# A change to a kernel

A Trainium2 kernel in Tile for eight cores. Each change is traced through the code before it is run; then its result is given, and at the end why.

## The inputs

From the reference program:

~~~python
D_MODEL = 1024
BATCH = 1
SEQ = 2048
DEPTH = 1
CHUNK = 64
HEAD_DIM = 64
N_HEADS_SB = 4
N_HEADS_CH = 8
CONV_CH = 256
CONV_WIDTH = 3
N_PREV_CHUNKS = 8
BAND = (N_PREV_CHUNKS + 1) * CHUNK
REL_CLIP = 128
Q_BLOCK = 128
D_SB = N_HEADS_SB * HEAD_DIM
D_CH = N_HEADS_CH * HEAD_DIM
D_MIX = D_SB + D_CH + CONV_CH
D_IN = 3 * D_SB + 3 * D_CH + 3 * CONV_CH
N_OUT_GROUPS = D_MIX // HEAD_DIM
D_FF = ((8 * D_MODEL // 3 + 255) // 256) * 256
EPS = 1e-6
kernel_name = "hybrid_stickbreak_chunkattn_shortconv_block"
_drawn_inputs = setup_float32
def setup_float32(seed: int = 0) -> dict:
    key = jax.random.key(0)
    ks = jax.random.split(key, 14)
    f32 = jnp.float32
    def gain(k, n):
        return 1.0 + 0.02 * jax.random.normal(k, (DEPTH, n), f32)
    return {
        "x": jax.random.normal(ks[0], (BATCH, SEQ, D_MODEL), f32),
        "attn_norm_w": gain(ks[1], D_MODEL),
        "w_in": jax.random.normal(ks[2], (DEPTH, D_MODEL, D_IN), f32) * D_MODEL ** -0.5,
        "q_norm_w": gain(ks[3], HEAD_DIM),
        "k_norm_w": gain(ks[4], HEAD_DIM),
        "rel_bias": 0.1 * jax.random.normal(ks[5], (DEPTH, N_HEADS_CH, 2 * REL_CLIP + 1), f32),
        "conv_w": jax.random.normal(ks[6], (DEPTH, CONV_WIDTH, CONV_CH), f32) * CONV_WIDTH ** -0.5,
        "out_norm_w": gain(ks[7], D_MIX),
        "w_out": jax.random.normal(ks[8], (DEPTH, D_MIX, D_MODEL), f32) * D_MIX ** -0.5,
        "ffn_norm_w": gain(ks[9], D_MODEL),
        "w_gate": jax.random.normal(ks[10], (DEPTH, D_MODEL, D_FF), f32) * D_MODEL ** -0.5,
        "w_up": jax.random.normal(ks[11], (DEPTH, D_MODEL, D_FF), f32) * D_MODEL ** -0.5,
        "w_down": jax.random.normal(ks[12], (DEPTH, D_FF, D_MODEL), f32) * D_FF ** -0.5,
    }
def setup_float32(seed=0):
    import zlib
    import numpy as np
    out = dict(_drawn_inputs(seed))
    spreads = {}
    factors = {'q_norm_w': 4.525,
     'k_norm_w': 5.723,
     'out_norm_w': 3.726,
     'ffn_norm_w': 5.106,
     'rel_bias': 3.528}
    for name, (base, spread) in spreads.items():
        noise = np.random.default_rng([zlib.crc32(name.encode()), seed]).standard_normal(out[name].shape)
        drawn = base * np.exp(spread * noise) if base else spread * noise
        out[name] = __import__('jax').numpy.asarray(drawn.astype(out[name].dtype))
    for name, factor in factors.items():
        out[name] = (out[name] * factor).astype(out[name].dtype)
    return out
def setup_inputs():
    return {k: jnp.asarray(v).astype(jnp.bfloat16) for k, v in setup_float32(0).items()}
~~~

## The kernel

This version passes the check below. Parts that the changes do not touch are left out, as marked.

~~~python
from contextlib import ExitStack
import numpy as np
import concourse.bass as bass
import concourse.tile as tile
from concourse import mybir
BF = mybir.dt.bfloat16
FP = mybir.dt.float32
HF = mybir.dt.float16
AF = mybir.ActivationFunctionType
OP = mybir.AluOpType
AX = mybir.AxisListType
EPS = 1e-6
GROUPS = [list(range(8))]
NEG = -30000.0
def input_shard_spec():
    return {"rel_bias": (None, ("core_a", "core_b", "hbm"), None)}
def kernel(tc, ins, outs):
    nc = tc.nc
    out = outs[0]
    pid = nc.sync.partition_id()
    pidg = nc.gpsimd.partition_id()
    def dep(after, before):
        tc.add_manual_dep(
            after.ins, before.ins.name,
            mybir.DependencyInfo(mybir.DependencyClass.NoSync, mybir.DependencyReason.DATA),
            reason="order",
        )
    state = {"load": None, "phase": []}
    def act_phase(name):
        ld = nc.scalar.preload_act_table_set(name)
        for i in state["phase"]:
            dep(ld, i)
        state["load"] = ld
        state["phase"] = [ld]
    def act(*a, **k):
        i = nc.scalar.activation(*a, **k)
        dep(i, state["load"])
        state["phase"].append(i)
        return i
    with (
# ... lines 41 to 44 left out
        tc.tile_pool(name="dram", bufs=1, space=bass.MemoryType.DRAM) as dp,
        tc.psum_pool(name="ps", bufs=1) as pp,
        tc.manual_schedule(engines={mybir.EngineType.PE, mybir.EngineType.Activation, mybir.EngineType.DVE}),
    ):
        g = nc.gpsimd
        v = nc.vector
        mm = nc.tensor.matmul
        KQ, V0, VW = 384, 384, 132
        MSG = KQ + 2 * VW
        def et(name, dt=FP):
            return pp.tile([128, 512 if dt == FP else 1024], dt, name=name, tag="e", bufs=6)
        def wide(name):
            return pp.tile([128, 1024], FP, name=name, tag="o", bufs=1)
        def rows(a):
            return a.rearrange("(r p) -> r p", p=128)
        onw = ins["out_norm_w"]
        prm0 = cp.tile([8, 128], BF, name="prm0")
        prm = cp.tile([32, 128], BF, name="prm")
        prh = cp.tile([1, 128], BF, name="prh")
        rbrow = cp.tile([1, 384], BF, name="rbrow")
        rbt = cp.tile([1, 384], BF, name="rbt")
        ident = cp.tile([128, 128], BF, name="ident")
        identh = cp.tile([128, 128], HF, name="identh")
        zer = cp.tile([128, 512], BF, name="zer")
        v.memset(zer[:], 0.0)
        v.memset(prm[:], 0.0)
        v.memset(rbt[:], 0.0)
        nc.scalar.dma_start(out=prm0[:], in_=rows(ins["attn_norm_w"][0, :]))
        nc.scalar.dma_start(out=prm[8:16, :], in_=rows(ins["ffn_norm_w"][0, :]))
        nc.scalar.dma_start(out=prm[16:24, :], in_=rows(onw[0, :]))
        nc.scalar.dma_start(out=prm[24:30, :], in_=ins["conv_w"][0].rearrange("w (r p) -> (w r) p", p=128))
        act_phase("natural_log_exp_and_others")
        x = ins["x"]
        xr = ap.tile([128, 2, 1024], BF, name="xr")
        for t in range(2):
            nc.sync.dma_start(out=xr[:, t, :], in_=x[0, bass.ds(pid * 256 + t * 128, 128), :])
        table = np.zeros((8, 128, 8), np.float32)
        for c in range(8):
            table[c, :, 0] = 1.0 if c > 0 else 0.0
            table[c, :, 1] = float(c % 2)
            table[c, :, 2] = 1.0 - float(c % 2)
# ... lines 86 to 91 left out
        ct = cp.tile([128, 8], FP, name="ct")
        xh = kp.tile([128, 1024], BF, name="xh", tag="b2", bufs=4)
        g.memset(ident[:], 0.0)
        g.affine_select(out=ident[:], in_=ident[:], pattern=[[-1, 128]], compare_op=OP.not_equal, fill=1.0, base=0, channel_multiplier=1)
        v.tensor_copy(out=identh[:], in_=ident[:])
        g.dma_start(out=ct[:], in_=tab[bass.ds(pidg, 1), :, :].rearrange("c p n -> (c p) n"))
        g.dma_start(out=rbrow[0:1, 0:257], in_=ins["rel_bias"][0, 0:1, :])
        g.dma_start(out=xh[0:2, :], in_=x[0, bass.ds((pidg * 256 + 2046) % 2048, 2), :])
        g.dma_start(out=prm[30:31, 0:64], in_=ins["q_norm_w"][0:1, :])
        g.dma_start(out=prm[30:31, 64:128], in_=ins["k_norm_w"][0:1, :])
        w_in = ins["w_in"][0].rearrange("(k p) n -> p k n", p=128)
        wi = {}
        def w8(shape, name):
            return wp.tile(shape, BF, name=name, tag="w8", bufs=9)
        def ldw(*parts):
            t = w8([128, 8, 512], "wi")
            o = 0
            for a, n in parts:
                nc.sync.dma_start(out=t[:, :, o:o + n], in_=w_in[:, :, a:a + n])
                for q in range(0, n, 64):
                    wi[a + q] = (t, o + q)
                o += n
        def wcol(k, c0, n):
            t, o = wi[c0]
            return t[:, k, o:o + n]
# ... lines 117 to 124 left out
        anti = cp.tile([128, 128], BF, name="anti")
        blk = cp.tile([128, 128], BF, name="blk")
        wm65 = cp.tile([65, 128], BF, name="wm65")
        negT = cp.tile([128, 128], HF, name="negT")
        dmask = kp.tile([128, 128], FP, name="dmask", tag="b2", bufs=4)
        farm = cp.tile([128, 64], BF, name="farm")
        fark = cp.tile([128, 64], BF, name="fark")
        cw = cp.tile([128, 144], HF, name="cw")
        H = cp.tile([128, 256], BF, name="H")
        def sel(t, base, pat, cm, cmp, fill):
            g.affine_select(out=t[:], in_=t[:], pattern=pat, compare_op=cmp, fill=fill, base=base, channel_multiplier=cm)
# ... lines 136 to 141 left out
        srcA = ap.tile([128, 8, MSG], HF, name="srcA", tag="t8a", bufs=1)
        recvA = ap.tile([128, 8, MSG], HF, name="recvA", tag="t11", bufs=1)
        qa = ap.tile([128, 2048], HF, name="qa")
        ka = ap.tile([128, 2048], HF, name="ka")
        mp = ap.tile([128, 16, 65], BF, name="mp")
        mx = cp.tile([128, 16], FP, name="mx")
        mxd = cp.tile([128, 16], FP, name="mxd")
# ... lines 149 to 163 left out
        for t in range(2):
            v.memset(srcA[:, :, V0 + t * VW + 64:V0 + t * VW + 65], 1.0)
            v.memset(srcA[:, :, V0 + t * VW + 129:V0 + t * VW + 132], 0.0)
        g.memset(qa[64:128, :], 0.0)
        g.memset(ka[64:128, :], 0.0)
        g.memset(ka[64:65, :], 1.0)
        cols = cp.tile([128, 40], FP, name="cols")
        nw = cp.tile([128, 8], FP, name="nw")
        pw = et("pw")
        def warm(n, cnt=512):
            for _ in range(n):
                mm(pw[:, 0:cnt], lhsT=zer[:, 0:128], rhs=zer[:, 0:cnt], start=True, stop=True)
        warm(12)
        pt = et("pt", BF)
        nc.tensor.transpose(pt[:, 0:8], prm0[:, :], ident[0:8, 0:8])
        v.tensor_copy(out=nw[:], in_=pt[:, 0:8])
        xT = ap.tile([128, 8, 258], HF, name="xT", tag="t4a", bufs=1)
        def rms_rows(src, n, d, tag):
            junk = kp.tile([128, 1024], BF, name="junk", tag="b2", bufs=4)
            st = kp.tile([128, 4], FP, name="st" + tag, bufs=4)
            act(junk[0:n, 0:d], src, AF.Square, accum_out=st[0:n, 0:1])
            act(st[0:n, 1:2], st[0:n, 0:1], AF.Ln, bias=EPS, scale=1.0 / d)
            act(st[0:n, 2:3], st[0:n, 1:2], AF.Exp, scale=-0.5)
            return st[0:n, 2:3]
        def bcol(c0, n, m):
            return cols[:, c0:c0 + n].unsqueeze(2).to_broadcast([128, n, m])
        xss = []
        for t in range(2):
            r = rms_rows(xr[:, t, :], 128, 1024, "x")
            xs = kp.tile([128, 1024], HF, name="xs", tag="b2", bufs=4)
            v.tensor_scalar(out=xs[:], in0=xr[:, t, :], scalar1=r, scalar2=None, op0=OP.mult)
            xss.append(xs)
        for t in range(2):
            px = et("px", HF)
            for k in range(8):
                nc.tensor.transpose(px[:, k * 128:(k + 1) * 128], xss[t][:, k * 128:(k + 1) * 128], identh[:])
            warm(3)
            nk = 8 if t == 0 else 4
            v.tensor_tensor(out=xT[:, 0:nk, t * 128:(t + 1) * 128], in0=px[:, 0:nk * 128].rearrange("p (k n) -> p k n", k=nk),
                            in1=nw[:, 0:nk].unsqueeze(2).to_broadcast([128, nk, 128]), op=OP.mult)
            for k in range(nk, 8):
                act(xT[:, k, t * 128:(t + 1) * 128], px[:, k * 128:(k + 1) * 128], AF.Copy, scale=nw[:, k:k + 1])
        v.tensor_copy(out=srcA[64:128, :, 0:256].rearrange("p s (i c) -> p s i c", i=2),
                      in_=ct[64:128, 5:7].unsqueeze(1).unsqueeze(3).to_broadcast([64, 8, 2, 128]))
        rbc = cp.tile([1, 1], FP, name="rbc")
        v.tensor_copy(out=rbc[:], in_=rbrow[0:1, 256:257])
        v.tensor_scalar(out=rbt[0:1, 0:257], in0=rbrow[0:1, 0:257], scalar1=rbc[:, 0:1], scalar2=None, op0=OP.subtract)
        rbd = dp.tile([1, 384], BF, name="rbd")
        nc.sync.dma_start(out=rbd[:], in_=rbt[:])
        rbv = rbd[:]
        nc.sync.dma_start(out=H[:], in_=bass.AP(rbv.tensor, rbv.offset + 1, [[1, 128], [1, 256]]))
        def mm2(po_, lo, c0, c1):
            for k in range(8):
                for half_, cc_ in ((0, c0), (1, c1)):
                    mm(po_[half_ * 64:half_ * 64 + 64, lo:lo + 256], lhsT=wcol(k, cc_, 64), rhs=xT[:, k, 0:256], start=(k == 0), stop=(k == 7))
        def mm1(po_, lo, c0):
            for k in range(8):
                mm(po_[:, lo:lo + 256], lhsT=wcol(k, c0, 128), rhs=xT[:, k, 0:256], start=(k == 0), stop=(k == 7))
# ... lines 222 to 231 left out
        for e in range(2):
            dst = sA5[:, :, e, :, 256:384]
            src = pq[e * 64:e * 64 + 64].rearrange("p (i u c) -> p i u c", i=2, u=2)
            if e == 0:
                v.tensor_scalar(out=dst, in0=src, scalar1=0.125, scalar2=None, op0=OP.mult)
            else:
                act(dst, src, AF.Copy, scale=0.125)
        def exchange(recv, src, acquire=None):
            with tc.collective(replica_groups=GROUPS, shared_outs=[recv], sems=1) as cc:
                inc = cc.remote_dma_broadcast_einops(recv, src, remote_sem=cc.sems[0], rearrange="R p S c -> S p R c")
                cc.wait_inc(cc.sems[0], inc, acquire=[recv])
        exchange(recvA[:, :, 0:KQ], srcA[:, :, 0:KQ])
        ptc = et("ptc", BF)
        nc.tensor.transpose(ptc[:, 0:32], prm[:, :], ident[0:32, 0:32])
        v.tensor_copy(out=cols[:, 0:32], in_=ptc[:, 0:32])
        wqk = cp.tile([128, 1], FP, name="wqk")
        v.tensor_scalar(out=wqk[0:64, :], in0=cols[0:64, 30:31], scalar1=0.125, scalar2=None, op0=OP.mult)
        v.tensor_copy(out=wqk[64:128, :], in_=cols[64:128, 30:31])
        srcB = ap.tile([128, 8, 256], HF, name="srcB", tag="t4b", bufs=1)
        recvB = ap.tile([128, 8, 256], HF, name="recvB")
        pend = []
        def qk_norm():
            pb_, sq_, p_ = pend.pop(0)
            pm = et("pm")
            mm(pm[:], lhsT=blk[:], rhs=sq_[:], start=True, stop=True)
            rs = kp.tile([128, 512], FP, name="rs", tag="rs", bufs=2)
            act(rs[:], pm[:], AF.Ln, bias=EPS)
            act(rs[:], rs[:], AF.Exp, scale=-0.5)
            v.scalar_tensor_tensor(out=srcB[:, p_ * 2:p_ * 2 + 2, :].rearrange("p s c -> p (s c)"), in0=pb_[:],
                                   scalar=wqk[:, 0:1], in1=rs[:], op0=OP.mult, op1=OP.mult)
        for piece in range(4):
            pb = et("pb")
            for s in range(2):
                S = piece * 2 + s
                mm2(pb, s * 256, 768 + 64 * S, 1280 + 64 * S)
            sq = kp.tile([128, 512], BF, name="sq", tag="P", bufs=5)
# ... lines 268 to 271 left out
            if piece == 0:
                rh = rms_rows(xh[0:2, :], 2, 1024, "h")
                xhs = kp.tile([2, 1024], HF, name="xhs", tag="b2", bufs=4)
# ... lines 275 to 277 left out
        for t in range(2):
# ... lines 279 to 282 left out
            if t == 0:
# ... lines 284 to 286 left out
                Me = cp.tile([128, 128], HF, name="Me")
                Mo = cp.tile([128, 128], HF, name="Mo")
                Ne = cp.tile([128, 128], BF, name="Ne")
                No = cp.tile([128, 128], BF, name="No")
                v.tensor_scalar(out=Me[:], in0=dmask[:], scalar1=ct[:, 2:3], scalar2=ct[:, 1:2], op0=OP.mult, op1=OP.add)
                v.tensor_scalar(out=Mo[:], in0=dmask[:], scalar1=ct[:, 1:2], scalar2=None, op0=OP.mult)
                v.tensor_scalar(out=Ne[:], in0=Me[:], scalar1=1.0, scalar2=-NEG, op0=OP.subtract, op1=OP.mult)
                v.tensor_scalar(out=No[:], in0=Mo[:], scalar1=1.0, scalar2=-NEG, op0=OP.subtract, op1=OP.mult)
                MM, NM = (Me, Mo), (Ne, No)
            v.tensor_copy(out=vt[t][:, :, 0:64], in_=pc_[:].rearrange("p (s d) -> p s d", s=8))
        sbs = ExitStack()
        sbp = sbs.enter_context(tc.sbuf_pool(name="sb", bufs=1))
        pC = wide("pC")
        for b in range(2):
            mm(pC[:, b * 512:(b + 1) * 512], lhsT=zer[:, 0:128], rhs=zer[:], start=True, stop=False)
        def kA(kb):
            return recvA[:, kb // 2, (kb % 2) * 128:(kb % 2) * 128 + 128]
        def qA(lo_j, hi_j):
            return recvA[:, lo_j:hi_j, 256:384]
        sp = {}
        cpend = []
        def carry():
            kb, lo_j, hi_j = cpend.pop(0)
            mm(pC[:, lo_j * 128:hi_j * 128], lhsT=cw[:, 16 - kb:144 - kb], rhs=sp[kb][:, (lo_j - kb // 2) * 128:(hi_j - kb // 2) * 128],
               start=False, stop=(kb == 0))
        def sb1(kb, lo_j, hi_j):
            j0 = kb // 2
            n = (hi_j - lo_j) * 128
            pz = et("pz")
            mm(pz[:, 0:n], lhsT=kA(kb), rhs=qA(lo_j, hi_j), start=True, stop=True)
            if kb not in sp:
                sp[kb] = sbp.tile([128, (8 - j0) * 128], HF, name=f"sp{kb}")
            o = (lo_j - j0) * 128
            act(sp[kb][:, o:o + n], pz[:, 0:n], AF.Softplus)
            if lo_j == j0:
                v.tensor_tensor(out=sp[kb][:, 0:128], in0=sp[kb][:, 0:128], in1=MM[kb % 2][:], op=OP.mult)
            cpend.append((kb, lo_j, hi_j))
            if len(cpend) > 2:
                carry()
        pieces = []
        for kb in range(15, -1, -1):
            j0 = kb // 2
            if j0 < 4:
                pieces += [(kb, 4, 8), (kb, j0, 4)]
            else:
                pieces += [(kb, j0, 8)]
        def sbn(n):
            for _ in range(n):
                if pieces:
                    sb1(*pieces.pop(0))
        sbn(2)
        pvs = et("pvs")
        for t in range(2):
            for k in range(8):
                mm(pvs[:, t * 256:(t + 1) * 256], lhsT=xT[:, k, t * 128:(t + 1) * 128], rhs=wcol(k, 512, 256), start=(k == 0), stop=(k == 7))
            v.tensor_copy(out=vt[t][:, :, 65:129].rearrange("p (h u) d -> p h u d", u=2),
                          in_=pvs[:, t * 256:(t + 1) * 256].rearrange("p (h d) -> p h d", h=4).unsqueeze(2).to_broadcast([128, 4, 2, 64]))
            sbn(2)
        exchange(recvA[:, :, V0:MSG], srcA[:, :, V0:MSG])
        ph = et("ph", HF)
        for k in range(8):
            nc.tensor.transpose(ph[:, 2 * k:2 * k + 2], xhs[:, k * 128:(k + 1) * 128], identh[0:2, 0:2])
        pth = et("pth", BF)
        nc.tensor.transpose(pth[:, 0:1], prh[:, :], ident[0:1, 0:1])
        v.tensor_tensor(out=xT[:, :, 256:258], in0=ph[:, 0:16].rearrange("p (k n) -> p k n", k=8),
                        in1=nw[:].unsqueeze(2).to_broadcast([128, 8, 2]), op=OP.mult)
        v.tensor_copy(out=cols[:, 31:32], in_=pth[:, 0:1])
        v.tensor_tensor(out=cols[0:64, 32:33], in0=cols[0:64, 31:32], in1=ct[0:64, 2:3], op=OP.mult)
        v.tensor_tensor(out=cols[0:64, 33:34], in0=cols[0:64, 31:32], in1=ct[0:64, 1:2], op=OP.mult)
        v.tensor_tensor(out=cols[64:128, 34:35], in0=cols[64:128, 31:32], in1=ct[64:128, 4:5], op=OP.mult)
        v.tensor_tensor(out=cols[64:128, 35:36], in0=cols[64:128, 31:32], in1=ct[64:128, 3:4], op=OP.mult)
        yc = ap.tile([128, 2, 256], BF, name="yc")
        sqc = kp.tile([128, 512], BF, name="sqc", tag="sqc", bufs=1)
        ycf = kp.tile([128, 512], FP, name="ycf", tag="ycf", bufs=1)
        hcs = {}
        def conv1(c):
# ... lines 363 to 366 left out
            gc = kp.tile([128, 258], FP, name="gc", tag="b2", bufs=4)
            act(gc[:], pg[:, 0:258], AF.Copy)
            hc = kp.tile([128, 258], FP, name="hc", tag="hc", bufs=1)
            v.tensor_tensor(out=hc[:, 2:258], in0=px_[:, 0:256], in1=gc[:, 0:256], op=OP.mult)
            v.scalar_tensor_tensor(out=hc[:, 0:2], in0=px_[:, 256:258], scalar=ct[:, 0:1], in1=gc[:, 256:258], op0=OP.mult, op1=OP.mult)
            cv = kp.tile([128, 256], FP, name="cv", tag="cv", bufs=1)
# ... lines 373 to 376 left out
        def conv2(c):
            pgb = et("pgb")
            for k in range(8):
                mm(pgb[:, 0:256], lhsT=wcol(k, 2304 + c * 128, 128), rhs=xT[:, k, 0:256], start=(k == 0), stop=(k == 7))
            v.tensor_tensor(out=ycf[:, c * 256:(c + 1) * 256], in0=pgb[:, 0:256], in1=hcs[c][:], op=OP.mult)
            act(sqc[:, c * 256:(c + 1) * 256], ycf[:, c * 256:(c + 1) * 256], AF.Square)
        mrow = []
        dg = {}
        def rowneg():
            q0 = mrow.pop(0)
            pr = et("pr")
            for i in range(4):
                mm(pr[0:65, i * 128:(i + 1) * 128], lhsT=mp[:, q0 + i, :], rhs=ident[:], start=True, stop=True)
            act(qa[64:65, q0 * 128:q0 * 128 + 512], pr[64:65, :], AF.Copy)
        def ch1(t):
            if t % 4 == 0:
                dg["d"] = et("pD")
            pD = dg["d"]
            d0 = (t % 4) * 128
            lo = max(0, t - 4)
            off = 4 - (t - lo)
            qt = qa[:, t * 128:(t + 1) * 128]
            if t > 0:
                pS = et("pS")
                mm(pS[:, off * 128:512], lhsT=qt, rhs=ka[:, lo * 128:t * 128], start=True, stop=False)
                if t >= 4:
                    mm(pS[:, 0:64], lhsT=ident[:], rhs=farm[:], start=False, stop=False)
                mm(pS[:, 384:512], lhsT=H[:, 128:256], rhs=anti[:], start=False, stop=True)
            mm(pD[:, d0:d0 + 128], lhsT=qt, rhs=ka[:, t * 128:(t + 1) * 128], start=True, stop=False)
            mm(pD[:, d0:d0 + 128], lhsT=H[:, 0:128], rhs=anti[:], start=False, stop=True)
            if t > 0:
                v.tensor_reduce(out=mx[:, t:t + 1], in_=pS[:, off * 128:512], axis=AX.X, op=OP.max, negate=True)
            if t % 4 == 3:
                q0 = t - 3
                v.tensor_reduce(out=mxd[:, q0:q0 + 4], in_=pD[:].rearrange("p (i c) -> p i c", i=4), axis=AX.X, op=OP.max, negate=True)
                v.tensor_tensor(out=mp[:, q0:q0 + 4, 64:65], in0=mx[:, q0:q0 + 4].unsqueeze(2), in1=mxd[:, q0:q0 + 4].unsqueeze(2), op=OP.min)
                mrow.append(q0)
            elif t % 4 == 1 and mrow:
                rowneg()
# ... lines 416 to 429 left out
        wo = wp.tile([128, 8, 1024], BF, name="wo")
# ... lines 431 to 434 left out
        fw = []
        for f2 in range(11):
# ... lines 437 to 440 left out
            nc.sync.dma_start(out=t[:, :, 1, :], in_=wuv[:, :, f2 * 256:(f2 + 1) * 256])
            fw.append(t)
        wdv = ins["w_down"][0].rearrange("(k p) n -> p k n", p=128)
        wd = []
        for a in range(0, 22, 4):
            n = min(4, 22 - a)
            t = w8([128, 4, 1024], "wd")
            nc.sync.dma_start(out=t[:, 0:n, :], in_=wdv[:, a:a + n, :])
            wd.append(t)
        def split(b):
            cb = slice(b * 512, (b + 1) * 512)
            js = slice(b * 4, b * 4 + 4)
            tmp = kp.tile([128, 512], HF, name="ctmp", tag="P", bufs=5)
            act(recvA[64:80, js, 256:384], pC[64:80, cb].rearrange("p (j c) -> p j c", j=4), AF.Copy)
            act(tmp[96:112, :], pC[96:112, cb], AF.Copy)
            v.tensor_tensor(out=recvA[96:112, js, 256:384], in0=pC[96:112, cb].rearrange("p (j c) -> p j c", j=4),
                            in1=tmp[96:112, :].rearrange("p (j c) -> p j c", j=4), op=OP.subtract)
        srcC = ap.tile([128, 8, 256], BF, name="srcC", tag="t4a", bufs=1)
        recvC = ap.tile([128, 8, 256], BF, name="recvC")
        recvS = ap.tile([128, 8, 128], BF, name="recvS")
        srcS = ap.tile([128, 8, 128], BF, name="srcS")
        po = {}
        so = {}
        def chunk_item(gi, n_, kb, last):
            q0 = gi * 4
# ... lines 466 to 468 left out
            def front():
# ... lines 470 to 481 left out
                P = kp.tile([128, 512], HF, name="P", tag="P", bufs=5)
                act(P[:, 0:n], pT[:, 0:n], AF.Exp)
                return P
            def back(P):
                if n_ == 0:
                    po[gi] = et("po")
                mm(po[gi][0:65, c0:c0 + n], lhsT=recvA[:, kb // 2, V0 + (kb % 2) * VW:V0 + (kb % 2) * VW + 65], rhs=P[:, 0:n], start=(n_ == 0), stop=last)
                if last:
                    sqo = kp.tile([65, 512], BF, name="sqo", tag="sqo", bufs=2)
                    act(sqo[:], po[gi][0:65, :], AF.Square)
                    later.append([2, lambda: chunk_norm(gi, sqo)])
            return front, back
        def chunk_norm(gi, sqo):
            pmo = et("pmo")
            mm(pmo[:], lhsT=wm65[:], rhs=sqo[:], start=True, stop=True)
            rso = kp.tile([128, 512], FP, name="rso", tag="rs", bufs=2)
            act(rso[0:64, :], pmo[0:64, :], AF.Ln)
            act(rso[0:64, :], rso[0:64, :], AF.Exp, scale=-0.5)
            for e in range(2):
                v.scalar_tensor_tensor(out=srcC[e * 64:e * 64 + 64, gi * 2:gi * 2 + 2, :].rearrange("p s c -> p (s c)"), in0=po[gi][0:64, :],
                                       scalar=cols[0:64, 32 + e:33 + e], in1=rso[0:64, :], op0=OP.mult, op1=OP.mult)
            if gi == 3:
                exchange(recvC[:], srcC[:])
        def sb_item(kb, lo_j, hi_j):
            ob = lo_j * 128
            j0 = kb // 2
            ja = max(j0, lo_j)
            n = (hi_j - ja) * 128
            def front():
                pE = et("pE")
                mm(pE[:, 0:n], lhsT=kA(kb), rhs=qA(ja, hi_j), start=True, stop=False)
                if ja == j0:
                    mm(pE[:, 0:128], lhsT=ident[:], rhs=NM[kb % 2][:], start=False, stop=False)
                mm(pE[:, 0:n], lhsT=negT[:], rhs=sp[kb][:, (ja - j0) * 128:(hi_j - j0) * 128], start=False, stop=True)
                W = kp.tile([128, 512], HF, name="W", tag="P", bufs=5)
                act(W[:, 0:n], pE[:, 0:n], AF.Exp)
                return W
            def back(W):
                if "o" not in so:
                    so["o"] = wide("oS")
                oS = so["o"]
                if kb == 2 * hi_j - 1:
                    mm(oS[:, ob:ob + 512], lhsT=zer[:, 0:128], rhs=zer[:], start=True, stop=False)
                vb = V0 + (kb % 2) * VW + 1
                mm(oS[:, ja * 128:hi_j * 128], lhsT=recvA[:, kb // 2, vb:vb + 128], rhs=W[:, 0:n], start=False, stop=(kb == 0))
                if kb == 0:
                    b = lo_j // 4
                    cb = slice(b * 512, (b + 1) * 512)
                    sqs = kp.tile([128, 512], BF, name="sqs", tag="sqo", bufs=2)
                    act(sqs[:], oS[:, cb], AF.Square)
                    later.append([2, lambda: sb_norm(b, cb, sqs)])
            return front, back
        def sb_norm(b, cb, sqs):
            pms = et("pms")
            mm(pms[:], lhsT=blk[:], rhs=sqs[:], start=True, stop=True)
            rss = kp.tile([128, 512], FP, name="rss", tag="rs", bufs=2)
            act(rss[64:128, :], pms[64:128, :], AF.Ln, bias=EPS)
            act(rss[64:128, :], rss[64:128, :], AF.Exp, scale=-0.5)
            for e in range(2):
                v.scalar_tensor_tensor(out=srcS[e * 64:e * 64 + 64, b * 4:b * 4 + 4].rearrange("p s c -> p (s c)"), in0=so["o"][64:128, cb],
                                       scalar=cols[64:128, 34 + e:35 + e], in1=rss[64:128, :], op0=OP.mult, op1=OP.mult)
        def conv_norm():
            pmc = et("pmc")
            mm(pmc[:], lhsT=blk[:], rhs=sqc[:], start=True, stop=True)
            rsc = kp.tile([128, 512], FP, name="rsc", tag="rs", bufs=2)
            act(rsc[:], pmc[:], AF.Ln, bias=EPS)
            act(rsc[:], rsc[:], AF.Exp, scale=-0.5)
            for c in range(2):
                v.scalar_tensor_tensor(out=yc[:, c, :], in0=ycf[:, c * 256:(c + 1) * 256], scalar=cols[:, 22 + c:23 + c],
                                       in1=rsc[:, c * 256:(c + 1) * 256], op0=OP.mult, op1=OP.mult)
# ... lines 552 to 557 left out
        for kb in range(15, -1, -1):
            s1.append(sb_item(kb, 4, 8))
        for kb in range(7, -1, -1):
# ... lines 561 to 565 left out
        later = [[1, lambda: ch1(11)], [2, lambda: ch1(12)], [3, lambda: split(1)], [4, lambda: ch1(13)], [5, lambda: split(0)],
                 [6, lambda: ch1(14)], [7, lambda: ch1(15)], [9, rowneg], [11, conv_norm]]
        live = []
        while mrow:
            rowneg()
        def step():
            for l in later:
                l[0] -= 1
            while later and later[0][0] <= 0:
                later.pop(0)[1]()
# ... lines 576 to 583 left out
        yC = ap.tile([128, 4, 256], BF, name="yC")
        rC = recvC[:].rearrange("p (i e) c -> p i e c", e=2)
        v.tensor_tensor(out=yC[:], in0=rC[:, :, 0, :], in1=rC[:, :, 1, :], op=OP.add)
        py = {}
        for t in range(2):
# ... lines 589 to 594 left out
            for i, (l, w) in enumerate(passes):
                for b in range(2):
                    mm(py[t, b][:], lhsT=l, rhs=w[:, b * 512:(b + 1) * 512], start=(i == 0), stop=False)
                if t == 0 and i == 2:
                    while later:
                        later.pop(0)[1]()
        exchange(recvS[:], srcS[:])
        yS = ap.tile([128, 2, 256], BF, name="yS")
        rS = recvS[:].rearrange("p (i e t) c -> p i e t c", i=2, e=2)
        v.tensor_tensor(out=yS[:].rearrange("p i (t c) -> p i t c", t=2), in0=rS[:, :, 0, :, :], in1=rS[:, :, 1, :, :], op=OP.add)
        sbs.close()
        ffs = ExitStack()
        fp = ffs.enter_context(tc.sbuf_pool(name="ffn", bufs=2, reuse_waits="tile"))
        x1 = ap.tile([128, 2, 1024], FP, name="x1", tag="t8a", bufs=1)
        hT = ap.tile([128, 8, 256], BF, name="hT", tag="t4b", bufs=1)
        hss = []
        for t in range(2):
            tok = slice(t * 128, (t + 1) * 128)
            st = kp.tile([128, 4], FP, name="stf", bufs=2)
            for b in range(2):
                for i in range(2):
                    mm(py[t, b][:], lhsT=yS[:, i, tok], rhs=wo[:, i, b * 512:(b + 1) * 512], start=False, stop=(i == 1))
                junk = kp.tile([128, 512], BF, name="junkf", tag="P", bufs=5)
                act(junk[:], py[t, b][:], AF.Square, accum_out=st[:, b:b + 1])
            v.tensor_tensor(out=st[:, 2:3], in0=st[:, 0:1], in1=st[:, 1:2], op=OP.add)
            act(st[:, 2:3], st[:, 2:3], AF.Ln, bias=EPS, scale=1.0 / 1024)
            act(st[:, 3:4], st[:, 2:3], AF.Exp, scale=-0.5)
            hs = kp.tile([128, 1024], BF, name="hs", tag="b2", bufs=4)
            v.tensor_scalar(out=hs[:, 0:512], in0=py[t, 0][:], scalar1=st[:, 3:4], scalar2=None, op0=OP.mult)
            act(hs[:, 512:1024], py[t, 1][:], AF.Copy, scale=st[:, 3:4])
            hss.append(hs)
        pw = wide("pw2")
        warm(4)
        for t in range(2):
            hs = hss[t]
            for b in range(2):
                phx = et("phx", BF)
                for k in range(4):
                    nc.tensor.transpose(phx[:, k * 128:(k + 1) * 128], hs[:, b * 512 + k * 128:b * 512 + (k + 1) * 128], ident[:])
                v.tensor_tensor(out=hT[:, b * 4:b * 4 + 4, t * 128:(t + 1) * 128], in0=phx[:, 0:512].rearrange("p (k n) -> p k n", k=4),
                                in1=bcol(8 + b * 4, 4, 128), op=OP.mult)
            warm(4)
        for t in range(2):
            for b in range(2):
                v.tensor_copy(out=x1[:, t, b * 512:(b + 1) * 512], in_=py[t, b][:])
        act_phase("silu_and_others")
        aT = ap.tile([128, 22, 256], BF, name="aT", tag="t11", bufs=1)
        for f in range(22):
            pf = et("pf")
            for j in range(2):
                for k in range(8):
                    mm(pf[:, j * 256:(j + 1) * 256], lhsT=fw[f // 2][:, k, j, (f % 2) * 128:(f % 2) * 128 + 128], rhs=hT[:, k, :], start=(k == 0), stop=(k == 7))
            sg = kp.tile([128, 256], FP, name="sg", tag="rs", bufs=2)
            act(sg[:], pf[:, 0:256], AF.Silu)
            v.tensor_tensor(out=aT[:, f, :], in0=pf[:, 256:512], in1=sg[:], op=OP.mult)
        ov = out[0].rearrange("(r t p) n -> t p r n", r=8, t=2)
        for t in range(2):
            for b in range(2):
                pd = et("pd")
                for f in range(22):
                    mm(pd[:], lhsT=aT[:, f, t * 128:(t + 1) * 128], rhs=wd[f // 4][:, f % 4, b * 512:(b + 1) * 512], start=(f == 0), stop=(f == 21))
                yo = kp.tile([128, 512], BF, name="yo", tag="P", bufs=5)
                v.tensor_tensor(out=yo[:], in0=pd[:], in1=x1[:, t, b * 512:(b + 1) * 512], op=OP.add)
                ev = fp.tile([128, 8, 512], BF, name="ev", bufs=2)
                with tc.collective(replica_groups=GROUPS, shared_outs=[ev[:]], sems=1) as cc:
# ... lines 660 to 664 left out
~~~

## The check

Each version is built for the chip and then run in the instruction-level simulator with its race detector on. The run must end, and the outputs must be finite and agree with the reference within bounds. A version can fail by a data race, a semaphore race, a deadlock, NaN or inf, wrong values, a read of memory that it has not written, or a refusal by the build. The simulator fills memory that was never written with NaN and refuses most reads of bytes that still belong to an earlier tile. Tile gives a tile its slot at its first write; tiles of one tag take their slots in the order in which the code first writes them, while other ready work may be reordered; a deadlock over slots is found when the kernel is built. The race detector takes semaphore waits and drains, with what follows from them, as order. Queue order serves between TensorE's matmuls and transposes, except in the row-tile case below; on another engine it does not order a compute instruction's write after an earlier compute instruction's read, whatever the distance. It also counts as data races, when nothing orders them, two engines on one PSUM bank and 32-partition quadrant, reads included; two matmuls from different row tiles of one tiling mode into one bank and quadrant; and two Pool instructions in which different Q7 cores both read or both write the same 16 partitions, the cores being counted from each operand's start partition. A wait on an engine's compute instruction covers its earlier compute instructions. Most reads of SBUF or PSUM bytes last written under another tensor's name are refused, padding included.

## Change 1, to the kernel above

~~~diff
--- before.py
+++ after.py
@@ -53,12 +53,12 @@
         MSG = KQ + 2 * VW
         def et(name, dt=FP):
             return pp.tile([128, 512 if dt == FP else 1024], dt, name=name, tag="e", bufs=6)
-        def wide(name):
-            return pp.tile([128, 1024], FP, name=name, tag="o", bufs=1)
+        def ot(name):
+            return pp.tile([128, 512], FP, name=name, tag="o", bufs=2)
         def rows(a):
             return a.rearrange("(r p) -> r p", p=128)
         onw = ins["out_norm_w"]
-        prm0 = cp.tile([8, 128], BF, name="prm0")
+        prm0 = cp.tile([9, 128], BF, name="prm0")
         prm = cp.tile([32, 128], BF, name="prm")
         prh = cp.tile([1, 128], BF, name="prh")
         rbrow = cp.tile([1, 384], BF, name="rbrow")
@@ -69,10 +69,9 @@
         v.memset(zer[:], 0.0)
         v.memset(prm[:], 0.0)
         v.memset(rbt[:], 0.0)
-        nc.scalar.dma_start(out=prm0[:], in_=rows(ins["attn_norm_w"][0, :]))
-        nc.scalar.dma_start(out=prm[8:16, :], in_=rows(ins["ffn_norm_w"][0, :]))
-        nc.scalar.dma_start(out=prm[16:24, :], in_=rows(onw[0, :]))
-        nc.scalar.dma_start(out=prm[24:30, :], in_=ins["conv_w"][0].rearrange("w (r p) -> (w r) p", p=128))
+        nc.scalar.dma_start(out=prm0[0:8, :], in_=rows(ins["attn_norm_w"][0, :]))
+        nc.scalar.dma_start(out=prm0[8:9, 0:64], in_=ins["q_norm_w"][0:1, :])
+        nc.scalar.dma_start(out=prm0[8:9, 64:128], in_=ins["k_norm_w"][0:1, :])
         act_phase("natural_log_exp_and_others")
         x = ins["x"]
         xr = ap.tile([128, 2, 1024], BF, name="xr")
@@ -97,8 +96,9 @@
         g.dma_start(out=ct[:], in_=tab[bass.ds(pidg, 1), :, :].rearrange("c p n -> (c p) n"))
         g.dma_start(out=rbrow[0:1, 0:257], in_=ins["rel_bias"][0, 0:1, :])
         g.dma_start(out=xh[0:2, :], in_=x[0, bass.ds((pidg * 256 + 2046) % 2048, 2), :])
-        g.dma_start(out=prm[30:31, 0:64], in_=ins["q_norm_w"][0:1, :])
-        g.dma_start(out=prm[30:31, 64:128], in_=ins["k_norm_w"][0:1, :])
+        g.dma_start(out=prm[8:16, :], in_=rows(ins["ffn_norm_w"][0, :]))
+        g.dma_start(out=prm[16:24, :], in_=rows(onw[0, :]))
+        g.dma_start(out=prm[24:30, :], in_=ins["conv_w"][0].rearrange("w (r p) -> (w r) p", p=128))
         w_in = ins["w_in"][0].rearrange("(k p) n -> p k n", p=128)
         wi = {}
         def w8(shape, name):
@@ -168,15 +168,15 @@
         g.memset(ka[64:128, :], 0.0)
         g.memset(ka[64:65, :], 1.0)
         cols = cp.tile([128, 40], FP, name="cols")
-        nw = cp.tile([128, 8], FP, name="nw")
+        nw = cp.tile([128, 9], FP, name="nw")
         pw = et("pw")
         def warm(n, cnt=512):
             for _ in range(n):
                 mm(pw[:, 0:cnt], lhsT=zer[:, 0:128], rhs=zer[:, 0:cnt], start=True, stop=True)
         warm(12)
         pt = et("pt", BF)
-        nc.tensor.transpose(pt[:, 0:8], prm0[:, :], ident[0:8, 0:8])
-        v.tensor_copy(out=nw[:], in_=pt[:, 0:8])
+        nc.tensor.transpose(pt[:, 0:9], prm0[:, :], ident[0:9, 0:9])
+        v.tensor_copy(out=nw[:], in_=pt[:, 0:9])
         xT = ap.tile([128, 8, 258], HF, name="xT", tag="t4a", bufs=1)
         def rms_rows(src, n, d, tag):
             junk = kp.tile([128, 1024], BF, name="junk", tag="b2", bufs=4)
@@ -198,7 +198,7 @@
             for k in range(8):
                 nc.tensor.transpose(px[:, k * 128:(k + 1) * 128], xss[t][:, k * 128:(k + 1) * 128], identh[:])
             warm(3)
-            nk = 8 if t == 0 else 4
+            nk = 4
             v.tensor_tensor(out=xT[:, 0:nk, t * 128:(t + 1) * 128], in0=px[:, 0:nk * 128].rearrange("p (k n) -> p k n", k=nk),
                             in1=nw[:, 0:nk].unsqueeze(2).to_broadcast([128, nk, 128]), op=OP.mult)
             for k in range(nk, 8):
@@ -241,12 +241,9 @@
                 inc = cc.remote_dma_broadcast_einops(recv, src, remote_sem=cc.sems[0], rearrange="R p S c -> S p R c")
                 cc.wait_inc(cc.sems[0], inc, acquire=[recv])
         exchange(recvA[:, :, 0:KQ], srcA[:, :, 0:KQ])
-        ptc = et("ptc", BF)
-        nc.tensor.transpose(ptc[:, 0:32], prm[:, :], ident[0:32, 0:32])
-        v.tensor_copy(out=cols[:, 0:32], in_=ptc[:, 0:32])
         wqk = cp.tile([128, 1], FP, name="wqk")
-        v.tensor_scalar(out=wqk[0:64, :], in0=cols[0:64, 30:31], scalar1=0.125, scalar2=None, op0=OP.mult)
-        v.tensor_copy(out=wqk[64:128, :], in_=cols[64:128, 30:31])
+        v.tensor_scalar(out=wqk[0:64, :], in0=nw[0:64, 8:9], scalar1=0.125, scalar2=None, op0=OP.mult)
+        v.tensor_copy(out=wqk[64:128, :], in_=nw[64:128, 8:9])
         srcB = ap.tile([128, 8, 256], HF, name="srcB", tag="t4b", bufs=1)
         recvB = ap.tile([128, 8, 256], HF, name="recvB")
         pend = []
@@ -296,9 +293,9 @@
             v.tensor_copy(out=vt[t][:, :, 0:64], in_=pc_[:].rearrange("p (s d) -> p s d", s=8))
         sbs = ExitStack()
         sbp = sbs.enter_context(tc.sbuf_pool(name="sb", bufs=1))
-        pC = wide("pC")
+        pC = [ot("pC") for b in range(2)]
         for b in range(2):
-            mm(pC[:, b * 512:(b + 1) * 512], lhsT=zer[:, 0:128], rhs=zer[:], start=True, stop=False)
+            mm(pC[b][:], lhsT=zer[:, 0:128], rhs=zer[:], start=True, stop=False)
         def kA(kb):
             return recvA[:, kb // 2, (kb % 2) * 128:(kb % 2) * 128 + 128]
         def qA(lo_j, hi_j):
@@ -307,7 +304,8 @@
         cpend = []
         def carry():
             kb, lo_j, hi_j = cpend.pop(0)
-            mm(pC[:, lo_j * 128:hi_j * 128], lhsT=cw[:, 16 - kb:144 - kb], rhs=sp[kb][:, (lo_j - kb // 2) * 128:(hi_j - kb // 2) * 128],
+            b = lo_j // 4
+            mm(pC[b][:, (lo_j - 4 * b) * 128:(hi_j - 4 * b) * 128], lhsT=cw[:, 16 - kb:144 - kb], rhs=sp[kb][:, (lo_j - kb // 2) * 128:(hi_j - kb // 2) * 128],
                start=False, stop=(kb == 0))
         def sb1(kb, lo_j, hi_j):
             j0 = kb // 2
@@ -319,9 +317,9 @@
             o = (lo_j - j0) * 128
             act(sp[kb][:, o:o + n], pz[:, 0:n], AF.Softplus)
             if lo_j == j0:
-                v.tensor_tensor(out=sp[kb][:, 0:128], in0=sp[kb][:, 0:128], in1=MM[kb % 2][:], op=OP.mult)
+                g.tensor_tensor(out=sp[kb][:, 0:128], in0=sp[kb][:, 0:128], in1=MM[kb % 2][:], op=OP.mult)
             cpend.append((kb, lo_j, hi_j))
-            if len(cpend) > 2:
+            if len(cpend) > 4:
                 carry()
         pieces = []
         for kb in range(15, -1, -1):
@@ -335,12 +333,12 @@
                 if pieces:
                     sb1(*pieces.pop(0))
         sbn(2)
-        pvs = et("pvs")
-        for t in range(2):
+        for t in range(2):
+            pvs = et("pvs")
             for k in range(8):
-                mm(pvs[:, t * 256:(t + 1) * 256], lhsT=xT[:, k, t * 128:(t + 1) * 128], rhs=wcol(k, 512, 256), start=(k == 0), stop=(k == 7))
+                mm(pvs[:, 0:256], lhsT=xT[:, k, t * 128:(t + 1) * 128], rhs=wcol(k, 512, 256), start=(k == 0), stop=(k == 7))
             v.tensor_copy(out=vt[t][:, :, 65:129].rearrange("p (h u) d -> p h u d", u=2),
-                          in_=pvs[:, t * 256:(t + 1) * 256].rearrange("p (h d) -> p h d", h=4).unsqueeze(2).to_broadcast([128, 4, 2, 64]))
+                          in_=pvs[:, 0:256].rearrange("p (h d) -> p h d", h=4).unsqueeze(2).to_broadcast([128, 4, 2, 64]))
             sbn(2)
         exchange(recvA[:, :, V0:MSG], srcA[:, :, V0:MSG])
         ph = et("ph", HF)
@@ -348,8 +346,11 @@
             nc.tensor.transpose(ph[:, 2 * k:2 * k + 2], xhs[:, k * 128:(k + 1) * 128], identh[0:2, 0:2])
         pth = et("pth", BF)
         nc.tensor.transpose(pth[:, 0:1], prh[:, :], ident[0:1, 0:1])
+        ptc = et("ptc", BF)
+        nc.tensor.transpose(ptc[:, 0:32], prm[:, :], ident[0:32, 0:32])
+        v.tensor_copy(out=cols[:, 0:31], in_=ptc[:, 0:31])
         v.tensor_tensor(out=xT[:, :, 256:258], in0=ph[:, 0:16].rearrange("p (k n) -> p k n", k=8),
-                        in1=nw[:].unsqueeze(2).to_broadcast([128, 8, 2]), op=OP.mult)
+                        in1=nw[:, 0:8].unsqueeze(2).to_broadcast([128, 8, 2]), op=OP.mult)
         v.tensor_copy(out=cols[:, 31:32], in_=pth[:, 0:1])
         v.tensor_tensor(out=cols[0:64, 32:33], in0=cols[0:64, 31:32], in1=ct[0:64, 2:3], op=OP.mult)
         v.tensor_tensor(out=cols[0:64, 33:34], in0=cols[0:64, 31:32], in1=ct[0:64, 1:2], op=OP.mult)
@@ -387,7 +388,7 @@
             pr = et("pr")
             for i in range(4):
                 mm(pr[0:65, i * 128:(i + 1) * 128], lhsT=mp[:, q0 + i, :], rhs=ident[:], start=True, stop=True)
-            act(qa[64:65, q0 * 128:q0 * 128 + 512], pr[64:65, :], AF.Copy)
+            v.tensor_copy(out=qa[64:65, q0 * 128:q0 * 128 + 512], in_=pr[64:65, :])
         def ch1(t):
             if t % 4 == 0:
                 dg["d"] = et("pD")
@@ -448,12 +449,11 @@
             nc.sync.dma_start(out=t[:, 0:n, :], in_=wdv[:, a:a + n, :])
             wd.append(t)
         def split(b):
-            cb = slice(b * 512, (b + 1) * 512)
             js = slice(b * 4, b * 4 + 4)
             tmp = kp.tile([128, 512], HF, name="ctmp", tag="P", bufs=5)
-            act(recvA[64:80, js, 256:384], pC[64:80, cb].rearrange("p (j c) -> p j c", j=4), AF.Copy)
-            act(tmp[96:112, :], pC[96:112, cb], AF.Copy)
-            v.tensor_tensor(out=recvA[96:112, js, 256:384], in0=pC[96:112, cb].rearrange("p (j c) -> p j c", j=4),
+            act(tmp[96:112, :], pC[b][96:112, :], AF.Copy)
+            v.tensor_copy(out=recvA[64:80, js, 256:384], in_=pC[b][64:80, :].rearrange("p (j c) -> p j c", j=4))
+            v.tensor_tensor(out=recvA[96:112, js, 256:384], in0=pC[b][96:112, :].rearrange("p (j c) -> p j c", j=4),
                             in1=tmp[96:112, :].rearrange("p (j c) -> p j c", j=4), op=OP.subtract)
         srcC = ap.tile([128, 8, 256], BF, name="srcC", tag="t4a", bufs=1)
         recvC = ap.tile([128, 8, 256], BF, name="recvC")
@@ -503,7 +503,6 @@
             if gi == 3:
                 exchange(recvC[:], srcC[:])
         def sb_item(kb, lo_j, hi_j):
-            ob = lo_j * 128
             j0 = kb // 2
             ja = max(j0, lo_j)
             n = (hi_j - ja) * 128
@@ -517,28 +516,25 @@
                 act(W[:, 0:n], pE[:, 0:n], AF.Exp)
                 return W
             def back(W):
-                if "o" not in so:
-                    so["o"] = wide("oS")
-                oS = so["o"]
+                b = lo_j // 4
                 if kb == 2 * hi_j - 1:
-                    mm(oS[:, ob:ob + 512], lhsT=zer[:, 0:128], rhs=zer[:], start=True, stop=False)
+                    so[b] = ot("oS")
+                    mm(so[b][:], lhsT=zer[:, 0:128], rhs=zer[:], start=True, stop=False)
                 vb = V0 + (kb % 2) * VW + 1
-                mm(oS[:, ja * 128:hi_j * 128], lhsT=recvA[:, kb // 2, vb:vb + 128], rhs=W[:, 0:n], start=False, stop=(kb == 0))
+                mm(so[b][:, (ja - lo_j) * 128:(hi_j - lo_j) * 128], lhsT=recvA[:, kb // 2, vb:vb + 128], rhs=W[:, 0:n], start=False, stop=(kb == 0))
                 if kb == 0:
-                    b = lo_j // 4
-                    cb = slice(b * 512, (b + 1) * 512)
                     sqs = kp.tile([128, 512], BF, name="sqs", tag="sqo", bufs=2)
-                    act(sqs[:], oS[:, cb], AF.Square)
-                    later.append([2, lambda: sb_norm(b, cb, sqs)])
+                    act(sqs[:], so[b][:], AF.Square)
+                    later.append([2, lambda: sb_norm(b, sqs)])
             return front, back
-        def sb_norm(b, cb, sqs):
+        def sb_norm(b, sqs):
             pms = et("pms")
             mm(pms[:], lhsT=blk[:], rhs=sqs[:], start=True, stop=True)
             rss = kp.tile([128, 512], FP, name="rss", tag="rs", bufs=2)
             act(rss[64:128, :], pms[64:128, :], AF.Ln, bias=EPS)
             act(rss[64:128, :], rss[64:128, :], AF.Exp, scale=-0.5)
             for e in range(2):
-                v.scalar_tensor_tensor(out=srcS[e * 64:e * 64 + 64, b * 4:b * 4 + 4].rearrange("p s c -> p (s c)"), in0=so["o"][64:128, cb],
+                v.scalar_tensor_tensor(out=srcS[e * 64:e * 64 + 64, b * 4:b * 4 + 4].rearrange("p s c -> p (s c)"), in0=so[b][64:128, :],
                                        scalar=cols[64:128, 34 + e:35 + e], in1=rss[64:128, :], op0=OP.mult, op1=OP.mult)
         def conv_norm():
             pmc = et("pmc")
@@ -606,47 +602,75 @@
         ffs = ExitStack()
         fp = ffs.enter_context(tc.sbuf_pool(name="ffn", bufs=2, reuse_waits="tile"))
         x1 = ap.tile([128, 2, 1024], FP, name="x1", tag="t8a", bufs=1)
-        hT = ap.tile([128, 8, 256], BF, name="hT", tag="t4b", bufs=1)
-        hss = []
+        hT = ap.tile([128, 2, 8, 128], BF, name="hT", tag="t4b", bufs=1)
+        sts, hss = [], []
+        pw = ot("pw2")
+        def fnorm(t):
+            st = sts[t]
+            v.tensor_tensor(out=st[:, 2:3], in0=st[:, 0:1], in1=st[:, 1:2], op=OP.add)
+            act(st[:, 2:3], st[:, 2:3], AF.Ln, bias=EPS, scale=1.0 / 1024)
+            act(st[:, 3:4], st[:, 2:3], AF.Exp, scale=-0.5)
+            hs = kp.tile([128, 1024], BF, name="hs", tag="b2", bufs=4)
+            v.tensor_scalar(out=hs[:, 0:512], in0=py[t, 0][:], scalar1=st[:, 3:4], scalar2=None, op0=OP.mult)
+            if t == 0:
+                v.tensor_scalar(out=hs[:, 512:1024], in0=py[t, 1][:], scalar1=st[:, 3:4], scalar2=None, op0=OP.mult)
+            else:
+                act(hs[:, 512:1024], py[t, 1][:], AF.Copy, scale=st[:, 3:4])
+            hss.append(hs)
+        def ftrans(t):
+            for b in range(2):
+                phx = et("phx", BF)
+                for k in range(4):
+                    nc.tensor.transpose(phx[:, k * 128:(k + 1) * 128], hss[t][:, b * 512 + k * 128:b * 512 + (k + 1) * 128], ident[:])
+                v.tensor_tensor(out=hT[:, t, b * 4:b * 4 + 4, :], in0=phx[:, 0:512].rearrange("p (k n) -> p k n", k=4),
+                                in1=bcol(8 + b * 4, 4, 128), op=OP.mult)
         for t in range(2):
             tok = slice(t * 128, (t + 1) * 128)
             st = kp.tile([128, 4], FP, name="stf", bufs=2)
+            sts.append(st)
             for b in range(2):
                 for i in range(2):
                     mm(py[t, b][:], lhsT=yS[:, i, tok], rhs=wo[:, i, b * 512:(b + 1) * 512], start=False, stop=(i == 1))
                 junk = kp.tile([128, 512], BF, name="junkf", tag="P", bufs=5)
                 act(junk[:], py[t, b][:], AF.Square, accum_out=st[:, b:b + 1])
-            v.tensor_tensor(out=st[:, 2:3], in0=st[:, 0:1], in1=st[:, 1:2], op=OP.add)
-            act(st[:, 2:3], st[:, 2:3], AF.Ln, bias=EPS, scale=1.0 / 1024)
-            act(st[:, 3:4], st[:, 2:3], AF.Exp, scale=-0.5)
-            hs = kp.tile([128, 1024], BF, name="hs", tag="b2", bufs=4)
-            v.tensor_scalar(out=hs[:, 0:512], in0=py[t, 0][:], scalar1=st[:, 3:4], scalar2=None, op0=OP.mult)
-            act(hs[:, 512:1024], py[t, 1][:], AF.Copy, scale=st[:, 3:4])
-            hss.append(hs)
-        pw = wide("pw2")
-        warm(4)
-        for t in range(2):
-            hs = hss[t]
-            for b in range(2):
-                phx = et("phx", BF)
-                for k in range(4):
-                    nc.tensor.transpose(phx[:, k * 128:(k + 1) * 128], hs[:, b * 512 + k * 128:b * 512 + (k + 1) * 128], ident[:])
-                v.tensor_tensor(out=hT[:, b * 4:b * 4 + 4, t * 128:(t + 1) * 128], in0=phx[:, 0:512].rearrange("p (k n) -> p k n", k=4),
-                                in1=bcol(8 + b * 4, 4, 128), op=OP.mult)
-            warm(4)
+            if t == 0:
+                fnorm(0)
+        warm(5)
+        ftrans(0)
+        fnorm(1)
+        warm(2)
+        act_phase("silu_and_others")
+        aT = ap.tile([128, 22, 256], BF, name="aT", tag="t11", bufs=1)
+        pfs = {}
+        NS = 2
+        def gate_up(f, t=None):
+            if f not in pfs:
+                pfs[f] = ot("pf") if f < NS else et("pf")
+            pf = pfs[f]
+            for j in range(2):
+                for k in range(8):
+                    w = fw[f // 2][:, k, j, (f % 2) * 128:(f % 2) * 128 + 128]
+                    if t is None:
+                        mm(pf[:, j * 256:(j + 1) * 256], lhsT=w, rhs=hT[:, :, k, :], start=(k == 0), stop=(k == 7))
+                    else:
+                        mm(pf[:, j * 256 + t * 128:j * 256 + (t + 1) * 128], lhsT=w, rhs=hT[:, t, k, :], start=(k == 0), stop=(k == 7))
+        def swish(f):
+            sg = kp.tile([128, 256], FP, name="sg", tag="rs", bufs=2)
+            act(sg[:], pfs[f][:, 0:256], AF.Silu)
+            v.tensor_tensor(out=aT[:, f, :], in0=pfs[f][:, 256:512], in1=sg[:], op=OP.mult)
+        NS = 2
+        for f in range(NS):
+            gate_up(f, 0)
+        ftrans(1)
         for t in range(2):
             for b in range(2):
                 v.tensor_copy(out=x1[:, t, b * 512:(b + 1) * 512], in_=py[t, b][:])
-        act_phase("silu_and_others")
-        aT = ap.tile([128, 22, 256], BF, name="aT", tag="t11", bufs=1)
-        for f in range(22):
-            pf = et("pf")
-            for j in range(2):
-                for k in range(8):
-                    mm(pf[:, j * 256:(j + 1) * 256], lhsT=fw[f // 2][:, k, j, (f % 2) * 128:(f % 2) * 128 + 128], rhs=hT[:, k, :], start=(k == 0), stop=(k == 7))
-            sg = kp.tile([128, 256], FP, name="sg", tag="rs", bufs=2)
-            act(sg[:], pf[:, 0:256], AF.Silu)
-            v.tensor_tensor(out=aT[:, f, :], in0=pf[:, 256:512], in1=sg[:], op=OP.mult)
+        for f in range(NS):
+            gate_up(f, 1)
+            swish(f)
+        for f in range(NS, 22):
+            gate_up(f)
+            swish(f)
         ov = out[0].rearrange("(r t p) n -> t p r n", r=8, t=2)
         for t in range(2):
             for b in range(2):
~~~

### Trace

1. The hunks in order.
   - `wide` (one 2-bank tile) becomes `ot` (1-bank tiles, tag "o", bufs=2); `prm0` grows to 9 rows.
   - The q/k norm weights load into `prm0` row 8 on the ACT queue; three `prm` loads move to the Pool queue.
   - `nw` gets 9 columns, with a 9-column transpose.
   - `nk = 4` for both t.
   - `wqk` reads `nw[:, 8:9]`; the `ptc` transpose moves below `pth`.
   - `pC` becomes a two-tile list; `carry` is re-indexed.
   - The mask multiply goes to Pool; the carry lag goes from 2 to 4.
   - `pvs` becomes one tile per t.
   - `rowneg` uses DVE; `split` is reordered and partly on DVE.
   - `so` is keyed by b.
   - The FFN front is rewritten: `hT` is `[128, 2, 8, 128]`, `pf` 0 and 1 are on tag "o", and t=0 and t=1 halves are computed apart.

2. PSUM space. Tag "e" holds 6 banks and "o" holds 2 x 2 KiB, so 8 banks as before. `hT` is 2*8*128*2 = 4096 bytes, equal to `srcB` on "t4b". SBUF grows only by a column of `nw`.

3. `prm0`, `nw`, `wqk`. Is row 8 fully written? The loads cover 0:64 and 64:128 and rows 0:8, so all 9x128 elements exist. The transpose has stationary [9,128] and moving `ident[0:9, 0:9]`. Its output has 9 two-byte elements, an odd count. The Trainium skill's PSUM page says a 2-byte transpose writes pairs, and an odd last one zeroes the next half-word. That is `pt` column 9; the copy reads 0:9 only. Column 8 carries q on partitions 0:64 and k on 64:128, the layout `cols[:, 30]` had. Closed by `v.tensor_copy(out=nw[:], in_=pt[:, 0:9])`, which precedes `wqk`. The full-width use on the halo now slices `nw[:, 0:8]`, matching 8 blocks.

4. `prm` and the late `ptc`. `v.memset(prm[:], 0.0)` still covers rows 0:8, 30 and 31, and the three loads follow it as tracked writes. Does anything printed read `cols` earlier? Reads are columns 31 to 35 after `pth`, 22+c in `conv_norm`, and 8.. in `bcol`, all below the new copy. The copy writes 0:31 and `pth` writes 31. Lines 268-286 and the conv1 interior are partly left out, so a read there cannot be checked. The tiles `ph`, `pth`, `ptc` are held together, three of six "e" slots; earlier holders are freed by instructions ahead on ACT and DVE, so PE does not wait on anything behind it.

5. `nk = 4`. For t=0, DVE handles k=0..3 and ACT k=4..7 of the one-bank `px`. Two engines read one bank; this is a collision unless ordered. Tile serializes same-bank pairs of engines within a tensor. The columns written to `xT` are disjoint, and `scale=nw[:, k:k+1]` is fp32 per partition.

6. Carry into the split `pC`. First piece (15,7,8): b=1, columns (7-4)*128=384 to 512. Middle (7,4,8): b=1, 0 to 512; (7,3,4): b=0, 384 to 512. Last (0,0,4): b=0, 0 to 512. No piece crosses index 4. Each tile's zero matmul with start=True sets the bits of its own bank; later carries add. With lag 4, the queue holds up to four entries at the end; the drain lies in left-out lines. The `sp` tiles have distinct names with bufs=1, so a later read finds them intact.

7. Pool multiply. Is the instruction legal on Pool? Operands `sp[kb]`, `Me`/`Mo` are SBUF fp16, so no PSUM is touched. It reads after the ACT Softplus, and PE reads after it in `carry` and `sb_item`; those are cross-engine pairs Tile joins with semaphores. All operands start at partition 0 and span 128, so each Q7 core touches its own 16 partitions, and neighbouring multiplies write different `sp` tiles. Neighbouring Pool memsets touch other tensors, so they share no bytes with the multiplies. Can Pool block for ever against an exchange? The multiply for kb=15 needs the first exchange; the third exchange needs `vt` from `pvs`, whose PE position follows only carries of already masked pieces. No arrow returns.

8. `pvs` and `rowneg`. Each `pvs` is read over 0:256, all written. `rowneg` copies `pr[64:65, :]` to the same partition of `qa`; PE writes rows 0:65 first, and the DVE reductions feeding `mp` are earlier on DVE. No cycle.

9. `split`. ACT writes `tmp[96:112]`; DVE then copies rows 64:80 and subtracts on 96:112. The subtract has one PSUM and one SBUF input, which the vector rules allow. PSUM reads by ACT and DVE of the bank are ordered by Tile. Would a different rounding of the two fp16 highs matter? Only the fp16 conversion is repeated, on another engine, from the same fp32 values; `tmp` and the copied high part agree to at most a rounding step.

10. Tag "o" slots. The order of first writes is `pC[0]`, `pC[1]`, `so[1]` (kb=15), `so[0]` (kb=7), `pw2`, `pf0`, `pf1`. Previously the `oS` write needed both halves of `pC` free, after both splits; now it needs one slot, so its wait is no stronger. `so[0]` needs the other half. `pw2` needs one `so` tile read by `sb_norm`; both norms are emitted before. `pf0` takes the other slot, and `pf1` the slot of `pw2`, whose last printed use is `warm(2)` ahead of it. Each `so` column index stays within 512: kb=15 gives 384..512, kb=0 gives 0..512.

11. FFN front. `fnorm(0)` comes after both t=0 Squares, so `st[:, 0:2]` exist; `fnorm(1)` follows `ftrans(0)` in every queue. PE order: `py` t=0, t=1, warm, `ftrans(0)`, warm, `pf0`/`pf1` t=0, `ftrans(1)`, then t=1 halves. Four `py` plus two `phx` fill "e"; the second pair of `phx` waits on DVE evacuations already queued. `pf2` needs an "e" slot freed by `phx` or by the x1 copies, which precede `swish` on DVE.

12. Do four start=True groups in one `pf` bank destroy each other? Each group of eight finishes before the next opens in that bank. The skill says start clears bits and not data, so columns 0:128, 256:384, 128:256, 384:512 all survive. `swish` follows `gate_up(f, 1)`. For f from 2 to 21, `hT[:, :, k, :]` yields 2x128 columns in token order. The table load comes after the last Ln/Exp/Copy, through `state["phase"]`; only Silu follows.

13. Weighing. No printed line leaves an access unordered, unwritten or mis-indexed. The riskiest new access is the "o" rotation through `pw2` into `pf1`, closed by `warm(2)` standing before `gate_up(1, 0)` on PE. Remaining doubt sits in the left-out carry drain and possible early readers of `cols`. The forecast is that the version should pass.

Verdict before the run: it passes the check (chance of passing: 86 in 100).

### Result

The version passed the check.

## Why change 1 passed

A near version deadlocked:

~~~text
concourse.bass_interp.DeadlockException: Deadlock detected!
Tile fw_925 (needed by I-926, InstDMACopy from kernel.py::441) is waiting for a slot of tag 'w8' of pool 'wts' (bufs=9); all of that tag's slots are held by fw_889, fw_893, fw_897, fw_901, fw_905, fw_909, fw_913, fw_917, fw_921.
Tile phx_1543 (needed by I-1544, InstMatmult from kernel.py::624) is waiting for a slot of tag 'e' of pool 'ps' (bufs=6); all of that tag's slots are held by pf_1509, pf_1526, py_1406, py_1407, py_1429, py_1430.
If the tiles on a line above must be live at the same time, raise bufs= for their tag or give some of them another tag.
[cut]
~~~

From that version to this one:

~~~diff
--- before.py
+++ after.py
@@ -643,7 +643,8 @@
         aT = ap.tile([128, 22, 256], BF, name="aT", tag="t11", bufs=1)
         pfs = {}
+        NS = 2
         def gate_up(f, t=None):
             if f not in pfs:
-                pfs[f] = et("pf")
+                pfs[f] = ot("pf") if f < NS else et("pf")
             pf = pfs[f]
             for j in range(2):
~~~

The place most likely to break is slots in the new FFN front. When `ftrans(1)` runs, four `py` tiles still hold tag "e" (bufs=6): their readers `v.tensor_copy(out=x1[:, t, b * 512:(b + 1) * 512], in_=py[t, b][:])` are written after `ftrans(1)`. `gate_up(f, 0)` for f=0 and 1 opens two `pf` tiles that stay live until `swish(f)`, which follows `gate_up(f, 1)`, which reads the `hT` half that `ftrans(1)` writes.

In the near version both `pf` came from `et`. The message shows it: `phx_1543` waits while `pf_1509`, `pf_1526` and `py_1406`, `py_1407`, `py_1429`, `py_1430` hold all six slots. The `pf` cannot end before that `phx`, and the `py` are released only by instructions behind it in the scheduled DVE order. The `fw`/w8 line is likely a consequence: its slots wait for matmuls behind the block.

`pfs[f] = ot("pf") if f < NS else et("pf")` with `NS = 2` moves both to tag "o", leaving 6 - 4 = 2 slots for `phx`. "o" has two slots: both `so` tiles end with `sb_norm`, `pw2` with `warm(2)`, all earlier. The deciding rule, a slot is reused only after its holder's last access, comes from the message and Tile.

On a chip. No chip run of this version is shown, and a pass in the simulator leaves that open.

The trace in hindsight. Steps 10 and 11 decided it: "o" hands its slots to `pf0` and `pf1`, and four `py` plus two `phx` just fill "e". Step 11 did not say that the `py` readers stand behind `ftrans(1)`, which makes that count essential.

Step 7 is false at "`pvs`, whose PE position follows only carries of already masked pieces": with lag 4 and `sbn(2)` before each `pvs`, at most four pieces are queued, so no carry precedes either `pvs`. Its conclusion survives.

Step 13's choice of `warm(2)` as the key line is narrower than the real risk.

Steps 4 and 6 left early `cols` readers and the carry drain open on left-out lines; the pass settles both for the simulator.

To carry over. When a change keeps accumulators open across a stage that needs tiles of a shared tag, count every live holder of that tag there, including those whose last readers are written later, and check that enough slots remain.
